# A change to a kernel

A Trainium2 kernel in raw Bass. Each change is traced through the code before it is run; then its result is given, and at the end why.

## The inputs

From the reference program:

~~~python
D_MODEL = 2048
BATCH = 1
SEQ = 512
DEPTH = 1
DEC_BATCH = 8
DEC_SEQ = 4
PAST_LEN = 2048
PAGE_SIZE = 128
MIX_WIDTH = D_MODEL
MLA_WIDTH = MIX_WIDTH // 2
CMLP_WIDTH = MIX_WIDTH - MLA_WIDTH
V_HEAD = 128
MLA_HEADS = MLA_WIDTH // V_HEAD
QK_NOPE = 128
QK_ROPE = 64
Q_RANK = 512
KV_RANK = 256
CHUNK = 128
CMLP_GW = 128
CMLP_GROUPS = CMLP_WIDTH // CMLP_GW
D_IN = Q_RANK + KV_RANK + QK_ROPE + 2 * CMLP_WIDTH
MEM_LEN = 256
MEM_HEADS = 4
MEM_HD = 128
MEM_INNER = MEM_HEADS * MEM_HD
D_FF = 4 * D_MODEL
Q_BLOCK = 128
ROPE_THETA = 10000.0
EPS = 1e-6
MLA_SCALE = (QK_NOPE + QK_ROPE) ** -0.5
kernel_name = 'hymba_mla_chunkmlp_decoder_step'
~~~

The reference program's inputs, by name, type and shape:

~~~text
x_prompt: float32 [1, 512, 2048]
x_sample: float32 [8, 4, 2048]
cache_kv_latent: float32 [1, 160, 128, 256]
cache_k_rope: float32 [1, 160, 128, 64]
cache_mem_k: float32 [1, 8, 256, 4, 128]
cache_mem_v: float32 [1, 8, 256, 4, 128]
page_table: int32 [8, 16]
mem_prompt: float32 [1, 256, 2048]
norm_mix_g: float32 [1, 2048]
w_in: float32 [1, 2048, 2880]
q_norm_g: float32 [1, 512]
w_q_up: float32 [1, 512, 1536]
kv_norm_g: float32 [1, 256]
w_uk: float32 [1, 256, 8, 128]
w_uv: float32 [1, 256, 8, 128]
v_norm_g: float32 [1, 1024]
w_spatial: float32 [1, 8, 128, 128]
b_spatial: float32 [1, 8, 128]
attn_out_g: float32 [1, 1024]
cmlp_out_g: float32 [1, 1024]
w_out: float32 [1, 2048, 2048]
norm_mem_g: float32 [1, 2048]
mem_in_g: float32 [1, 2048]
w_mem_q: float32 [1, 2048, 512]
w_mem_k: float32 [1, 2048, 512]
w_mem_v: float32 [1, 2048, 512]
w_mem_o: float32 [1, 512, 2048]
norm_ffn_g: float32 [1, 2048]
w_ffn_up: float32 [1, 2048, 8192]
w_ffn_down: float32 [1, 8192, 2048]
final_norm_g: float32 [2048]
~~~

## The kernel

This version passes the check below. Parts that the changes do not touch are left out, as marked.

~~~python
from contextlib import ExitStack
import concourse.bass as bass
from concourse import mybir
F32 = mybir.dt.float32
F32R = mybir.dt.float32r
I32 = mybir.dt.int32
ALU = mybir.AluOpType
ACT = mybir.ActivationFunctionType
AX = mybir.AxisListType.X
P = 128
D = 2048
KD = D // P
NP, NB, TS = 512, 8, 4
NS = NB * TS
TOK = NP + NS
HALF = TOK // 2
HEADS, ROPE, RT = 8, 64, 2
PAST, PAGE = 2048, 128
PAGES = PAST // PAGE
QUART = PAGES // 4
MEM, MH = 256, 4
MB = MEM // P
FFN_CHUNKS, CHUNK_TILES = 8, 8
EPS = 1e-6
MLA_SCALE = float((128 + ROPE) ** -0.5)
MEM_SCALE = float(128 ** -0.5)
PASSES = ((0, 0), (0, 1), (1, 0))
Z_Q, Z_KV, Z_PE, Z_V, Z_U, Z_TILES = 0, 4, 6, 7, 15, 23
U_IN, U_MEMK, U_MEMV = 0, 46, 54
U_QUP, U_KV, U_OUT, U_MEMQ, U_MEMO, U_FFN = 62, 68, 72, 104, 112, 120
UNITS = U_FFN + FFN_CHUNKS * 32
# ... lines 32 to 41 left out
GAINS = {}
# ... lines 43 to 48 left out
C_ID, C_ONE, C_COS, C_SIN = 0, 128, 256, 256 + TOK
C_CAUSAL = C_SIN + TOK
C_TRIL = C_CAUSAL + 128
C_BLOCK = C_TRIL + 128
C_NEW = C_BLOCK + NS
N_CONST = C_NEW + NB * NS
class Chain:
    def __init__(self, eng, sem):
        self.eng, self.sem, self.n, self.loop = eng, sem, 0, None
    def __call__(self, ins):
        ins.then_inc(self.sem, 1)
        self.n += 1
        self.eng.wait_ge(self.sem, self.n if self.loop is None else self.loop + self.n)
    def enter(self, i, per):
        self.base, self.per, self.n0 = self.n, per, self.n
        self.loop, self.n = i * per + self.base, 0
# ... lines 65 to 71 stand in the diff
        ARENA = 16512
        del arena
        at_end = [ARENA]
        def place(name, shape, dt, at):
            size = 4
            for s in shape[1:]:
                size *= s
            assert at % 32 == 0 and at + size <= 229344, (name, at, size)
            return nc.alloc_sbuf_tensor_at(name, shape, dt, offset=at)
        def fixed(name, shape, dt=F32):
            t = place(name, shape, dt, at_end[0])
            size = 4
            for s in shape[1:]:
                size *= s
            at_end[0] += (size + 31) // 32 * 32
            return t
        def sem(name):
            return ctx.enter_context(nc.semaphore(name))
        RAW = fixed("raw", [P, 4, 8, 128])
# ... lines 91 to 99 stand in the diff
        PES = fixed("k_rope_sample", [ROPE, NS])
        KNAT = fixed("latent_sample_rows", [NS, RT * 128])
        HM = fixed("head_max", [P, 4])
        HN = fixed("head_bias", [P, 4])
        HS = fixed("head_sum", [P, 4])
# ... lines 105 to 118 stand in the diff
        T = TOK * 4
        XG = place("xg", [P, 2, KD, TOK], F32R, TB)
        Z = place("z", [P, Z_TILES, TOK], F32, TB + 32 * T)
        X = place("x", [P, KD, TOK], F32, TB + 32 * T)
# ... lines 123 to 131 left out
        KVH = place("latent_split", [P, 2, RT, TOK], F32R, TB + 50176)
        PEH = place("k_rope_split", [P, 2, NP], F32R, TB + 58880)
        VT = place("v_rows", [P, 4, 1024], F32, TB)
        VTS = place("v_rows_sample", [NS, 1024], F32, TB + 16384)
        Q = place("q_heads", [P, 12, TOK], F32, TB + 60 * T)
# ... lines 137 to 143 stand in the diff
        VH = place("v_head_split", [P, 2, 4, 128], F32R, TB + 24576)
        NAT = place("page_rows", [P, PAGES, 256], F32, TB + 28672)
        PTH = []
        off = 45056
# ... lines 148 to 154 stand in the diff
        QM = place("mem_q", [P, MH, TOK], F32, TB + 48 * T)
        QMH = [place(f"mem_q_split{s}", [P, 2, NP], F32R, TB + 113152 + 4096 * s) for s in range(2)]
        PTM = place("mem_probs_t", [P, 2, MB, NP], F32R, TB + 121344)
        KMR = place("mem_k_raw", [P, MH, MEM], F32, TB + 129536)
# ... lines 159 to 161 left out
        CK = place("cache_k_sb", [P, NB, MH, MEM], F32, TB)
        CV = place("cache_v_sb", [P, NB, MB, 512], F32, TB + 32768)
# ... lines 164 to 167 left out
        PSUM = ctx.enter_context(nc.psum_tensor("psum", [P, 8, 512], F32))
        ident, ones = C[:, C_ID:C_ID + 128], C[:, C_ONE:C_ONE + 128]
        P_AT = (0, 128, 384, 768)
        ld_c, ld_g, ld_m, ld_sp, ld_uk, ld_uv, ld_x2, ld_mk, ld_ck, ld_pg = [
# ... lines 172 to 178 stand in the diff
        vch = sem("vector_steps")
        xg_hi, xg_lo = sem("split_hi"), sem("split_lo")
        sq, added, stat_sum, root, rstd = [sem(n) for n in "squared added squares_summed rooted rstd_ready".split()]
        eps_ok = sem("eps_ready")
        m_scaled, m_hi, m_lo = sem("mem_scaled"), sem("mem_hi"), sem("mem_lo")
        q_n, kv_n, pe_n, v_n = sem("q_normed"), sem("latent_normed"), sem("k_rope_ready"), sem("v_normed")
        gelu = sem("gelu_done")
        pj_hi, pj_lo = sem("proj_hi"), sem("proj_lo")
        tr, tr_out = sem("transposed"), sem("transposed_out")
# ... lines 188 to 200 stand in the diff
        msc, mnb, mex, mpn, mpt, mpth, mptl, mpv, mo = [
            sem(n) for n in ("mem_scored mem_bias_ready mem_exp mem_probs_ready mem_probs_t mem_probs_t_hi "
                             "mem_probs_t_lo mem_valued mem_head_out").split()]
        cs = sem("mem_sample_pe")
        cd = sem("mem_sample_dve")
        ca = sem("mem_sample_act")
        oh, olo = sem("mem_out_hi"), sem("mem_out_lo")
        fsq = sem("ffn_squared")
        ks_ok, half_used, sum_ok = sem("sample_latents_kept"), sem("unit_half_used"), sem("residual_squares_summed")
        h_lo = sem("ffn_hidden_lo")
# ... lines 211 to 249 stand in the diff
            sp.wait_ge(st_y, 64)
        @block.gpsimd
        def _(pool):
            pool.sem_inc(w_lo, 4)
            with pool.Fori(0, UNITS // 4) as i:
                for s in range(4):
                    pool.wait_ge(w_hi, i * 4 + (s + 1))
                    nc.gpsimd.tensor_tensor(HL[s % 2][:, 1, :, :], RAW[:, s, :, :], HL[s % 2][:, 0, :, :].bitcast(F32),
                                            ALU.subtract).then_inc(w_lo, 1)
# ... lines 259 to 264 stand in the diff
            act.dma_start(C[:, :], consts).then_inc(ld_c, 16)
            act.dma_start(MR[:, :, :], mem_t).then_inc(ld_m, 16)
            act.dma_start(PTAB[:, :], pages).then_inc(ld_pg, 16)
            act.dma_start(WT[:, :, :], w_sp_t).then_inc(ld_sp, 16)
            act.dma_start(W4[:, :, :], w_sp_4).then_inc(ld_sp, 16)
            act.dma_start(BS[:, :, :], b_sp).then_inc(ld_sp, 16)
            def hi(n):
                act.wait_ge(ld_w[n % 4], 16 * (n // 4 + 1))
                if n >= 2:
                    act.wait_ge(w_used, n - 1)
                nc.scalar.copy(HL[n % 2][:, 0, :, :], RAW[:, n % 4, :, :]).then_inc(w_hi, 1)
            def hi_loop(i, k, first, per=4):
                n = first + k
                act.wait_ge(ld_w[n % 4], (i * (per // 4) + (n // 4 + 1)) * 16)
                act.wait_ge(w_used, i * per + (n - 1))
                nc.scalar.copy(HL[n % 2][:, 0, :, :], RAW[:, n % 4, :, :]).then_inc(w_hi, 1)
            def square(name, k, src, w=TOK):
                if k == 0:
# ... lines 283 to 285 left out
                    nc.scalar.activation(ACC[:, 0:w], src, ACT.Square).then_inc(sq, 1)
# ... lines 287 to 291 left out
                nc.scalar.activation(TMP[k % 2][:, 0:w], src, ACT.Square).then_inc(sq, 1)
            def sqrt(name, dst, bank, width, w, free):
# ... lines 294 to 296 left out
                if w == TOK:
                    src = PSUM[:, bank:bank + 2, 0:HALF]
                    out = dst[:, :].rearrange("p (a n) -> p a n", a=2)
                else:
                    src, out = PSUM[:, bank, 0:w], dst[:, 0:w]
                nc.scalar.activation(out, src, ACT.Sqrt, bias=EPSC[:, 0:1], scale=1.0 / width).then_inc(root, 1)
            act.wait_ge(ld_g, 16)
            for k in range(KD):
                act.wait_ge(ld_x[k // 4], 16)
                nc.scalar.activation(XG[:, 0, k, :], X[:, k, :], ACT.Copy, scale=G[:, k:k + 1]).then_inc(xg_hi, 1)
# ... lines 307 to 358 left out
            def proj_hi(dst, src, ready, value):
                act.wait_ge(ready, value)
                nc.scalar.copy(dst, src).then_inc(pj_hi, 1)
# ... lines 362 to 369 left out
            act.dma_start(kv_t, Z[:, Z_KV:Z_KV + RT, :]).then_inc(st_out, 16)
            act.dma_start(pe_t, Z[0:ROPE, Z_PE, :]).then_inc(st_out, 16)
# ... lines 372 to 377 left out
            act.dma_start(WUK[:, :, :], w_uk_t).then_inc(ld_uk, 16)
# ... lines 379 to 393 left out
            sqrt("c", RX, 6, 1024, TOK, [(kv_n, 2)])
            for n in range(66, 72):
                hi(n)
            act.wait_ge(qabs_out, 2)
# ... lines 398 to 406 stand in the diff
                        last = nc.scalar.activation(PR[:, P_AT[qb]:P_AT[qb] + n], PSUM[:, qb, 0:n], ACT.Exp,
# ... lines 408 to 421 stand in the diff
                    act.wait_ge(pvs, NB + 1)
                nc.scalar.copy(XG[:, 0, k, :], Z[:, Z_U + k, :]).then_inc(a_hi, 1)
            act.wait_ge(uvs_out, 1)
            for k in range(8):
                square("a", k, Q[:, k, :])
            sqrt("a", RX, 6, 1024, TOK, [(c_n, 8)])
            hi(74)
            for k in range(8):
                act.wait_ge(a_n, k + 1)
                nc.scalar.copy(XG[:, 0, 8 + k, :], Q[:, k, :]).then_inc(a_hi, 1)
            act.wait_ge(a_lo, 16)
            act.dma_start(X[:, :, :], x_t).then_inc(ld_x2, 16)
# ... lines 434 to 442 left out
            def split_hi(name, first):
                for k in range(KD):
                    act.wait_ge(w_used, first)
                    act.wait_ge(t_out, {"x2": G_MEMQ, "x3": G_FFN}[name])
                    nc.scalar.activation(XG[:, 0, k, :], X[:, k, :], ACT.Copy,
                                         scale=G[:, GAINS[name] + k:GAINS[name] + k + 1]).then_inc(xg_hi, 1)
            split_hi("x2", U_MEMQ)
            act.wait_ge(ld_mk, 32)
            nc.scalar.copy(KMH[:, 0, :, :], KMR[:, :, :]).then_inc(kmh, 1)
            hi(106)
            nc.scalar.copy(VMH[:, 0, :, :], VMR[:, :, :]).then_inc(kmh, 1)
# ... lines 454 to 460 left out
            for h in range(MH):
# ... lines 462 to 464 left out
                nc.scalar.copy(QMH[h % 2][:, 0, :], QM[:, h, 0:NP]).then_inc(qmh, 1)
                act.wait_ge(mnb, h + 1)
                for qb in range(4):
                    last = nc.scalar.activation(PM[:, qb, :], PSUM[:, qb, 0:MEM], ACT.Exp, bias=HN[:, qb:qb + 1],
                                                scale=MEM_SCALE, accum_out=HS[:, qb:qb + 1])
                last.then_inc(mex, 1)
                for mb in range(MB):
                    act.wait_ge(mpt, 2 * h + mb + 1)
                    nc.scalar.copy(PTM[:, 0, mb, :], PSUM[:, 4 + mb, :]).then_inc(mpth, 1)
            act.wait_ge(cd, 3)
            nc.scalar.activation(PMS[:, 0:256], PMS[:, 0:256], ACT.Exp, scale=MEM_SCALE).then_inc(ca, 1)
            for k in range(MH):
                act.wait_ge(cd, 6)
                nc.scalar.copy(OMH[:, 0, k, :], QM[:, k, :]).then_inc(oh, 1)
# ... lines 479 to 507 left out
        def _(dve):
            step = Chain(dve, vch)
            tt, ts, stt = nc.vector.tensor_tensor, nc.vector.tensor_scalar, nc.vector.scalar_tensor_tensor
# ... lines 511 to 564 left out
            def rope(t):
# ... lines 566 to 653 left out
            for j in range(2, 12):
                q_out(j)
                if j == 5:
                    invert("c", RX)
                    for k in range(8):
                        g = GAINS["c"] + k
                        stt(Z[:, Z_U + k, :], Z[:, Z_U + k, :], G[:, g:g + 1], RX[:, :], ALU.mult, ALU.mult)\
                            .then_inc(c_n, 1)
            dve.wait_ge(t_out, G_QUP + 12)
            dve.wait_ge(st_out, 48)
            for h in range(4):
                dve.wait_ge(sc, h + 1)
                g = G_KV + h
                nc.vector.tensor_copy(KK[:, h, :], PSUM[:, 2 * (g % 2), :]).then_inc(t_out, 1)
            for j in range(2):
                rope(Q[:, 8 + j, :]).then_inc(q_ready, 1)
                dve.wait_ge(q_ready, j + 1)
            for kb in range(4):
                dve.wait_ge(sc, 5 + kb)
                g = G_KV + 4 + kb
                nc.vector.tensor_copy(VV[:, kb, 0:512], PSUM[:, 2 * (g % 2), :]).then_inc(t_out, 1)
            for j in range(2, 4):
                rope(Q[:, 8 + j, :]).then_inc(q_ready, 1)
                dve.wait_ge(q_ready, j + 1)
            for h in range(4, 8):
                dve.wait_ge(sc, 9 + h - 4)
                g = G_KV + 8 + h - 4
                nc.vector.tensor_copy(KK[:, h, :], PSUM[:, 2 * (g % 2), :]).then_inc(t_out, 1)
            for kb in range(4):
                dve.wait_ge(sc, 13 + kb)
# ... lines 684 to 690 left out
            for h in range(HEADS):
                src = Q[ROPE * (h % 2):ROPE * (h % 2) + ROPE, 8 + h // 2, NP:TOK].rearrange("p (b t) -> p b t", b=NB)
                last = nc.vector.tensor_copy(QRS[:, :, h, :], src)
            step(last)
            nc.vector.memset(PTH[3][:, 0, 0:128].bitcast(F32), 0.0)
            step(nc.vector.memset(PTH[3][:, 1, 0:128].bitcast(F32), 0.0))
            dve.wait_ge(qabs_out, 2)
            dve.wait_ge(t_out, G_KV + 16)
            def stage_qk(h, pair, hp, link):
                r = slice(ROPE * hp, ROPE * hp + ROPE)
# ... lines 701 to 781 stand in the diff
                tt(XG[:, 1, k, :], Z[:, Z_U + k, :], XG[:, 0, k, :].bitcast(F32), ALU.subtract).then_inc(a_lo, 1)
            dve.wait_ge(uvs, 1)
            nc.vector.tensor_copy(Q[:, 0:HEADS, NP:TOK], PSUM[:, 4, 0:HEADS * NS].rearrange("p (h s) -> p h s", h=HEADS))\
                .then_inc(uvs_out, 1)
            accumulate("a")
            invert("a", RX)
            for k in range(8):
                g = GAINS["a"] + k
                stt(Q[:, k, :], Q[:, k, :], G[:, g:g + 1], RX[:, :], ALU.mult, ALU.mult).then_inc(a_n, 1)
            for k in range(8):
                dve.wait_ge(a_hi, 9 + k)
                tt(XG[:, 1, 8 + k, :], Q[:, k, :], XG[:, 0, 8 + k, :].bitcast(F32), ALU.subtract).then_inc(a_lo, 1)
            def residual_loop(first_g, done, units_per_pair, trips, tiles=2):
                with dve.Fori(0, trips) as i:
                    step.enter(i, 2 * tiles)
                    for k in range(tiles):
# ... lines 798 to 801 left out
                        tt(x2, x2, banks(g), ALU.add).then_inc(t_out, 1)
# ... lines 803 to 812 left out
            dve.sem_inc(sum_ok, 1)
            split_lo("x2", 16)
            dve.wait_ge(kmh, 1)
            tt(KMH[:, 1, :, :], KMR[:, :, :], KMH[:, 0, :, :].bitcast(F32), ALU.subtract).then_inc(kml, 1)
            dve.wait_ge(kmh, 2)
            tt(VMH[:, 1, :, :], VMR[:, :, :], VMH[:, 0, :, :].bitcast(F32), ALU.subtract).then_inc(kml, 1)
            invert("x2", RX)
            for h in range(MH):
                g = G_MEMQ + h
                dve.wait_ge(w_used, U_MEMQ + 2 * h + 2)
                tt(two(QM[:, h, :]), banks(g), two(RX[:, :]), ALU.mult).then_inc(t_out, 1)
            for h in range(MH):
# ... lines 825 to 829 left out
                ts(HN[:, :], HM[:, :], -MEM_SCALE, None, ALU.mult).then_inc(mnb, 1)
# ... lines 831 to 846 left out
            ts(MDG[:, 0:128], ident, MQ[:, 0:1], None, ALU.mult).then_inc(cd, 1)
# ... lines 848 to 853 left out
            tt(MXM[:, 256:384], PMS[:, 0:128], PMS[:, 128:256], ALU.add).then_inc(cd, 1)
# ... lines 855 to 860 left out
            nc.vector.tensor_copy(QM[:, :, NP:TOK].rearrange("p h (b t) -> p h b t", b=NB),
                                  PSUM[:, 5, 0:128].rearrange("p (b h t) -> p h b t", b=NB, h=MH)).then_inc(cd, 1)
            for k in range(MH):
                dve.wait_ge(oh, k + 1)
                tt(OMH[:, 1, k, :], QM[:, k, :], OMH[:, 0, k, :].bitcast(F32), ALU.subtract).then_inc(olo, 1)
            step(nc.vector.memset(ACC[:, :], 0.0))
            residual_loop(G_MEMO, ((half_used, 7), (w_used, U_MEMO + 1)), 1, 8)
            dve.sem_inc(sum_ok, 1)
            split_lo("x3", 32)
            invert("x3", RX)
            with dve.Fori(0, FFN_CHUNKS) as c:
                with dve.Fori(0, CHUNK_TILES // 2) as p:
                    for t in range(2):
# ... lines 874 to 877 left out
                        stt(two(TMP[0][:, :]), banks(g), 0.0, two(RX[:, :]), ALU.max, ALU.mult).then_inc(t_out, 1)
# ... lines 879 to 881 left out
                        ts(hh, hs, 1.0, None, ALU.mult).then_inc(h_lo, 1)
                        dve.wait_ge(h_lo, j * 2 + 1)
                        tt(H[:, 1, bass.ds(p * 2 + t, 1), :], hs, hh.bitcast(F32), ALU.subtract).then_inc(h_lo, 1)
                with dve.Fori(0, 4) as p:
                    for t in range(4):
                        g = G_FFN + CHUNK_TILES + t
                        xs = X[:, bass.ds(p * 4 + t, 1), :].rearrange("p a (b n) -> p (a b) n", b=2)
                        dve.wait_ge(w_used, c * 32 + p * 4 + (U_FFN + 16 + t + 1))
                        tt(xs, xs, banks(g), ALU.add).then_inc(t_out, 1)
            accumulate("x4")
            invert("x4", RX)
            for k in range(KD):
                g = GAINS["x4"] + k
                stt(X[:, k, :], X[:, k, :], G[:, g:g + 1], RX[:, :], ALU.mult, ALU.mult).then_inc(y_ok, 1)
# ... lines 896 to 904 stand in the diff
                    for half in range(2):
                        last = mm(PSUM[:, s + half, 0:HALF], HL[slot][:, wp, blk, :],
                                  src[:, xp, k, HALF * half:HALF * (half + 1)],
                                  start=start and n == 0, stop=stop and n == 2)
                return last
            def wide_tile(g, n, i=None, per=0, tiles=0, ready=None):
# ... lines 911 to 914 left out
                for half in range(2):
                    pe.wait_ge(w_lo, n + half + 5 if i is None else i * per + (n + half + 5))
# ... lines 917 to 946 left out
            def mem_k(h):
                g = G_MEMK + h
                pe.wait_ge(t_out, g - 1)
                for half in range(2):
                    n = U_MEMK + 2 * h + half
                    pe.wait_ge(w_lo, n + 5)
# ... lines 953 to 1015 left out
            for j in range(12):
                g, n = G_QUP + j, U_QUP + j // 2
                pe.wait_ge(t_out, g - 1)
                if j % 2 == 0:
                    pe.wait_ge(w_lo, n + 5)
# ... lines 1021 to 1027 left out
            for group in range(2):
                n = U_KV + 2 * group
                pe.wait_ge(w_lo, n + 5)
                for h in range(4):
# ... lines 1032 to 1037 left out
                    last.then_inc(sc, 1)
                pe.wait_ge(sc, 8 * group + 4)
                pe.sem_inc(w_used, 1)
                pe.wait_ge(w_lo, n + 6)
                for kb in range(4):
                    g = G_KV + 8 * group + 4 + kb
                    pe.wait_ge(t_out, g - 1)
                    for k in range(RT):
                        for n3, (wp, xp) in enumerate(PASSES):
                            last = mm(PSUM[:, 2 * (g % 2), :], KVH[:, xp, k, 128 * kb:128 * kb + 128],
                                      HL[(n + 1) % 2][:, wp, 4 * k:4 * k + 4, :],
                                      start=k == 0 and n3 == 0, stop=k == RT - 1 and n3 == 2)
                    last.then_inc(sc, 1)
                pe.wait_ge(sc, 8 * group + 8)
                pe.sem_inc(w_used, 1)
            pe.wait_ge(ld_uk, 16)
            pe.wait_ge(t_out, G_KV)
            for r in range(RT):
                for h in range(HEADS):
                    last = mm(PSUM[:, 4 + r, NS * h:NS * h + NS], WUK[:, h, 128 * r:128 * r + 128], Q[:, h, NP:TOK],
                              start=True, stop=True)
# ... lines 1059 to 1114 stand in the diff
                        for n3, (vp, pp) in enumerate(PASSES):
# ... lines 1116 to 1125 stand in the diff
                for r in range(RT):
                    last = mm(PSUM[:, 4, NS * h:NS * h + NS], WUV[:, r, 128 * h:128 * h + 128], OL[:, r, h, :],
                              start=r == 0, stop=r == RT - 1)
            last.then_inc(uvs, 1)
            pe.wait_ge(h_out, HEADS + 1)
            sum_squares("a", 6)
            wide_tile(G_OUT, U_OUT, ready=(a_lo, 0))
            wide_tile(G_OUT + 1, U_OUT + 2)
# ... lines 1134 to 1178 left out
            nc.tensor.transpose(PSUM[:, 4, 0:128], MXM[:, 0:128], ident).then_inc(cs, 1)
            pe.wait_ge(cd, 2)
            mm(PSUM[:, 4, 128:256], ones, MDG[:, 0:128], start=True, stop=True).then_inc(cs, 1)
            pe.wait_ge(cd, 4)
            mm(PSUM[:, 4, 256:384], ones, MXM[:, 256:384], start=True, stop=True).then_inc(cs, 1)
# ... lines 1184 to 1228 left out
def kernel(x_prompt, x_sample, cache_kv_latent, cache_k_rope, cache_mem_k, cache_mem_v, page_table, mem_prompt,
# ... lines 1230 to 1265 left out
    w_stream = np.concatenate(stream, 0)
# ... lines 1267 to 1270 left out
    gains = np.concatenate([a(g).reshape(-1, P) for g in (norm_mix_g, q_norm_g, kv_norm_g, v_norm_g, attn_out_g,
                                                          cmlp_out_g, norm_mem_g, mem_in_g, norm_ffn_g,
                                                          final_norm_g)], 0).T
    consts = np.zeros((P, N_CONST), np.float32)
    consts[:, C_ID:C_ID + 128] = np.eye(P)
    consts[:, C_ONE:C_ONE + 128] = 1.0
    half = ROPE // 2
    pos = np.concatenate([np.arange(NP), np.tile(PAST + np.arange(TS), NB)]).astype(np.float32)
    inv = np.float32(10000.0) ** (-np.arange(half, dtype=np.float32) / np.float32(half))
    ang = pos[None, :] * inv.astype(np.float32)[:, None]
    cos, sin = np.cos(ang).astype(np.float32), np.sin(ang).astype(np.float32)
    consts[:, C_COS:C_COS + TOK] = np.concatenate([cos] * 4, 0)
    consts[:, C_SIN:C_SIN + TOK] = np.concatenate([-sin, sin, -sin, sin], 0)
    r = np.arange(P)
    consts[:, C_CAUSAL:C_CAUSAL + 128] = np.where(r[None, :] <= r[:, None], 0.0, -3e38)
# ... lines 1286 to 1295 stand in the diff
    wsp = a(w_spatial)[0]
    ins = {
        "w_stream": w_stream,
        "x_t": columns(x_all),
        "mem_t": columns(a(mem_prompt)[0]),
        "gains": gains,
        "consts": consts,
        "w_sp_t": wsp.transpose(2, 0, 1),
        "w_sp_4": np.tile(wsp[:, :TS, :TS].transpose(2, 0, 1), (NB, 1, NB)),
# ... lines 1305 to 1312 stand in the diff
        "mem_v_p": a(cache_mem_v)[0].reshape(NB, MB, P, MH * P).transpose(2, 0, 1, 3),
    }
    nc = bacc.Bacc("TRN2", target_bir_lowering=False, num_devices=1)
    arrays, args = {}, []
    for name, v in ins.items():
        v = np.ascontiguousarray(v)
        arrays[f"in_{name}"] = v
        args.append(nc.dram_tensor(f"in_{name}", v.shape, mybir.dt.from_np(v.dtype), kind="ExternalInput").ap())
    for i, shape in enumerate(_OUTS):
# ... lines 1322 to 1325 left out
    def rows(t):
# ... lines 1327 to 1334 left out
~~~

## The check

Each version is built for the chip and then run in the instruction-level simulator with its race detector on. The run must end, and the outputs must be finite and agree with the reference within bounds. A version can fail by a data race, a semaphore race, a deadlock, NaN or inf, wrong values, a read of memory that it has not written, or a refusal by the build. The simulator fills memory that was never written with NaN and refuses most reads of bytes that still belong to an earlier tile. The race detector takes semaphore waits and drains, with what follows from them, as order. Queue order serves between TensorE's matmuls and transposes, except in the row-tile case below; on another engine it does not order a compute instruction's write after an earlier compute instruction's read, whatever the distance. It also counts as data races, when nothing orders them, two engines on one PSUM bank and 32-partition quadrant, reads included; two matmuls from different row tiles of one tiling mode into one bank and quadrant; and two Pool instructions in which different Q7 cores both read or both write the same 16 partitions, the cores being counted from each operand's start partition. A wait on an engine's compute instruction covers its earlier compute instructions. Most reads of SBUF or PSUM bytes last written under another tensor's name are refused, padding included.

## Change 1, to the kernel above

~~~diff
--- before.py
+++ after.py
@@ -65,7 +65,7 @@
     def leave(self, trips):
         assert self.n == self.per, (self.n, self.per)
         self.loop, self.n = None, self.base + trips * self.per
-def trunk(nc, w_stream, x_t, mem_t, gains, consts, w_sp_t, w_sp_4, b_sp, w_uk_t, w_uv_p, pool_t, rope_t, pool_n,
+def trunk(nc, w_stream, x_t, mem_t, gains, consts, w_sp_t, w_sp_4, b_sp, w_uk_t, w_uv_p, pool_t, pool_n,
           pages, mem_k_t, mem_v_p, y_t, kv_t, pe_t, mk_t, mv_p, cv_t):
     with ExitStack() as ctx:
         arena = ctx.enter_context(nc.sbuf_tensor("arena", [P, 53200], F32))
@@ -91,9 +91,12 @@
         HL = [fixed(f"hl{s}", [P, 2, 8, 128], F32R) for s in range(2)]
         C = fixed("consts_sb", [P, N_CONST])
         G = fixed("gains_sb", [P, N_GAINS])
+        S_AT = at_end[0]
         RX = fixed("rstd_x", [P, TOK])
         TMP = [fixed(f"square{s}", [P, TOK]) for s in range(2)]
         ACC = fixed("square_sum", [P, TOK])
+        S = place("sample_scores", [NS, PAST + NS], F32, S_AT)
+        assert S_AT + (PAST + NS) * 4 <= at_end[0]
         QAS = fixed("q_abs_sample", [P, RT, NB, HEADS, TS])
         QRS = fixed("q_rope_sample", [ROPE, NB, HEADS, TS])
         KS = fixed("latent_sample", [P, RT, NS])
@@ -105,14 +108,13 @@
         HR = fixed("head_rsum", [P, 4])
         QA = fixed("q_abs_batch", [P, RT, NS])
         QR = fixed("q_rope_batch", [ROPE, NS])
-        MX = fixed("sample_max", [P, NS])
-        MQ = fixed("sample_max_col", [P, 1])
-        DG = fixed("sample_max_diag", [NS, NS])
-        MBC = fixed("sample_max_row", [P, NS])
-        SN = fixed("new_scores", [NS, NS])
-        PN = fixed("new_probs", [NS, NS])
-        SS = fixed("sample_sum", [P, NS])
-        RS = fixed("sample_rsum", [P, NS])
+        SMX = fixed("sample_quarter_max", [NS, 8])
+        SM = fixed("sample_max", [NS, 1])
+        SB = fixed("sample_bias", [NS, 1])
+        SS = fixed("sample_sum", [NS, 1])
+        SR = fixed("sample_rsum", [NS, 1])
+        PNT = fixed("new_probs_t", [NS, NS])
+        MQ = fixed("mem_sample_max_col", [P, 1])
         EPSC = fixed("eps", [P, 1])
         PTAB = fixed("page_ids", [1, NB * PAGES], I32)
         TB = at_end[0]
@@ -137,7 +139,8 @@
         KK = place("k_heads", [P, HEADS, NP], F32, TB + 63552)
         VV = place("v_heads", [P, 4, 1024], F32, TB + 79936)
         PR = place("probs", [P, 1280], F32, TB + 96320)
-        KT = place("page_cols", [P, 2, QUART, 384], F32, TB)
+        KT = [place(f"page_cols{q}", [P, QUART, 384], F32, at)
+              for q, at in enumerate((TB, TB + 6144, ARENA, ARENA + 6144))]
         QH = place("q_head_split", [P, 2, NP], F32R, TB + 12288)
         QRH = place("q_rope_head_split", [P, 2, NP], F32R, TB + 16384)
         KH = place("k_head_split", [P, 2, NP], F32R, TB + 20480)
@@ -148,7 +151,8 @@
         for kb, w in enumerate((512, 384, 256, 256)):
             PTH.append(place(f"probs_t{kb}", [P, 2, w], F32R, TB + off))
             off += 8 * w
-        PS = place("sample_probs", [P, PAGES, NS], F32, TB + 56320)
+        PST = place("sample_probs_t", [P, PAGES, NS], F32, TB + 56320)
+        SO = place("sample_latent_rows", [NS, RT * 128], F32, ARENA + 12288)
         WUK = place("w_uk_sb", [P, HEADS, 256], F32, TB + 55 * T)
         WUV = place("w_uv_sb", [P, RT, 1024], F32, TB + 55 * T)
         OL = place("latent_out_sample", [P, RT, HEADS, NS], F32, TB + 55 * T + 8192)
@@ -172,7 +176,7 @@
             sem(f"loaded_{n}") for n in "consts gains mem spatial w_uk w_uv x_again mem_kv mem_cache page_ids".split()]
         ld_x = [sem(f"loaded_x{c}") for c in range(4)]
         ld_w = [sem(f"loaded_unit_slot{s}") for s in range(4)]
-        ld_kt = [sem(f"loaded_page_cols{s}") for s in range(2)]
+        ld_kt = [sem(f"loaded_page_cols{q}") for q in range(4)]
         ld_nat = sem("loaded_page_rows")
         w_hi, w_lo, w_used = sem("unit_hi"), sem("unit_lo"), sem("unit_used")
         t_out = sem("tile_evacuated")
@@ -188,13 +192,14 @@
         mix, mix_out, mask_ok = sem("mixed"), sem("mixed_out"), sem("spatial_masked")
         q_ready, qabs, qabs_out = sem("q_ready"), sem("q_abs_done"), sem("q_abs_out")
         c_n = sem("c_normed")
-        stg, sc, nb, ex, pn = [sem(n) for n in
-                               "head_staged head_scored head_bias_ready head_exp head_probs_ready".split()]
+        stg_qk, stg_v, sc, nb, ex, pn = [
+            sem(n) for n in ("head_qk_staged head_v_staged head_scored head_bias_ready head_exp "
+                             "head_probs_ready").split()]
         pt, pt_hi, pt_lo, pv, h_out = [sem(n) for n in "probs_t probs_t_hi probs_t_lo head_valued head_out".split()]
-        qst, sn, kt_used, smx, mxt, dg, bc, ssub, sex, ssum, pvs, ol = [
-            sem(n) for n in ("sample_q_staged sample_scored page_cols_used sample_max_ready sample_max_t "
-                             "sample_diag sample_max_bc sample_shifted sample_exp sample_sum_ready sample_valued "
-                             "sample_out").split()]
+        qst, kt_used, s_max, s_out, sn, s_bias, sex, s_t, pst, pvs, s_rows, s_cols, ol = [
+            sem(n) for n in ("sample_q_staged quarter_scored quarter_max quarter_out new_keys_scored "
+                             "sample_bias_ready sample_exp sample_probs_transposed sample_probs_t_ready sample_valued "
+                             "sample_rows_ready sample_cols_done sample_out").split()]
         uvs, uvs_out = sem("sample_heads_done"), sem("sample_heads_out")
         a_n, a_hi, a_lo = sem("a_normed"), sem("merge_hi"), sem("merge_lo")
         kmh, kml, qmh, qml = sem("mem_kv_hi"), sem("mem_kv_lo"), sem("mem_q_hi"), sem("mem_q_lo")
@@ -211,39 +216,43 @@
         y_ok = sem("y_ready")
         st_out, st_y, st_mk = sem("stored_small"), sem("stored_y"), sem("stored_mem_kv")
         block = ctx.enter_context(nc.Block())
-        FIRST_UNITS = U_OUT + 4
         @block.sync
         def _(sp):
+            def load_unit(n, s, after):
+                sp.wait_ge(w_lo, after)
+                sp.dma_start(RAW[:, s, :, :], w_stream[bass.ds(n, 1), :, :, :].rearrange("a p b n -> (a p) b n"))\
+                    .then_inc(ld_w[s], 16)
             def load_units(first, n):
                 with sp.Fori(0, n // 4) as i:
                     for s in range(4):
-                        sp.wait_ge(w_lo, i * 4 + (first + s - 4 + 1 + 4))
-                        sp.dma_start(RAW[:, s, :, :], w_stream[bass.ds(i * 4 + (first + s), 1), :, :, :]
-                                     .rearrange("a p b n -> (a p) b n")).then_inc(ld_w[s], 16)
-            load_units(0, FIRST_UNITS)
+                        load_unit(i * 4 + (first + s), s, i * 4 + (first + s + 1))
+            load_units(0, U_OUT)
+            for s in range(2):
+                load_unit(U_OUT + s, s, U_OUT + s + 1)
             sp.wait_ge(ld_pg, 16)
             sp.wait_ge(w_used, U_KV)
+            sp.wait_ge(w_lo, U_OUT + 2 + 4)
             def page_ids(b, first):
                 return [sp.value_load(PTAB[0:1, bass.ds(b * PAGES + first + g, 1)], min_val=0,
                                       max_val=pool_n.shape[0] - 1) for g in range(QUART)]
             with sp.Fori(0, NB) as b:
                 for q in range(4):
-                    if q == 2:
-                        for first in range(0, PAGES, QUART):
-                            ids = page_ids(b, first)
-                            if first == 0:
-                                sp.wait_ge(pvs, b + 1)
-                            for g, pid in enumerate(ids):
-                                sp.dma_start(NAT[:, first + g, :], pool_n[bass.ds(pid, 1), :, :]
-                                             .rearrange("a p n -> (a p) n")).then_inc(ld_nat, 16)
                     ids = page_ids(b, q * QUART)
                     sp.wait_ge(kt_used, b * 4 + (q + 1))
                     for g, pid in enumerate(ids):
-                        sp.dma_start(KT[:, q % 2, g, 0:256], pool_t[bass.ds(pid, 1), :, :]
-                                     .rearrange("a p n -> (a p) n")).then_inc(ld_kt[q % 2], 16)
-                        sp.dma_start(KT[0:ROPE, q % 2, g, 256:384], rope_t[bass.ds(pid, 1), :, :]
-                                     .rearrange("a p n -> (a p) n")).then_inc(ld_kt[q % 2], 16)
-            load_units(FIRST_UNITS, UNITS - FIRST_UNITS)
+                        sp.dma_start(KT[q][:, g, :], pool_t[bass.ds(pid, 1), :, :].rearrange("a p n -> (a p) n"))\
+                            .then_inc(ld_kt[q], 16)
+                for first in range(0, PAGES, QUART):
+                    ids = page_ids(b, first)
+                    if first == 0:
+                        sp.wait_ge(pvs, b + 1)
+                    for g, pid in enumerate(ids):
+                        sp.dma_start(NAT[:, first + g, :], pool_n[bass.ds(pid, 1), :, :]
+                                     .rearrange("a p n -> (a p) n")).then_inc(ld_nat, 16)
+            sp.wait_ge(kt_used, 4 * NB + 4)
+            for s in range(2, 4):
+                load_unit(U_OUT + s, s, U_OUT + s + 1)
+            load_units(U_OUT + 4, UNITS - U_OUT - 4)
             for c in range(4):
                 sp.wait_ge(y_ok, 4 * c + 4)
                 sp.dma_start(y_t[:, 4 * c:4 * c + 4, :], X[:, 4 * c:4 * c + 4, :]).then_inc(st_y, 16)
@@ -259,6 +268,7 @@
         @block.scalar
         def _(act):
             act.sem_inc(fsq, 1)
+            act.sem_inc(pst, 1)
             act.dma_start(G[:, :], gains).then_inc(ld_g, 16)
             for c in range(4):
                 act.dma_start(X[:, 4 * c:4 * c + 4, :], x_t[:, 4 * c:4 * c + 4, :]).then_inc(ld_x[c], 16)
@@ -398,9 +408,14 @@
             act.dma_start(WUV[:, :, :], w_uv_p).then_inc(ld_uv, 16)
             hi(72)
             hi(73)
+            act.wait_ge(c_n, 8)
             with act.Fori(0, HEADS // 2) as i:
                 for hp in range(2):
                     h = i * 2 + hp
+                    def quarter_out(q):
+                        act.wait_ge(kt_used, h * 4 + (q + 5))
+                        nc.scalar.copy(S[:, 512 * q:512 * q + 512], PSUM[0:NS, 4 + q % 2, :]).then_inc(s_out, 1)
+                    quarter_out(0)
                     act.wait_ge(nb, h + 1)
                     for qb in range(4):
                         n = (qb + 1) * 128
@@ -408,14 +423,20 @@
                                                     bias=HN[:, qb:qb + 1], scale=MLA_SCALE,
                                                     accum_out=HS[:, qb:qb + 1])
                     last.then_inc(ex, 1)
+                    for q in range(1, 4):
+                        quarter_out(q)
+                    act.wait_ge(s_bias, h + 1)
+                    act.wait_ge(s_out, h * 4 + 4)
+                    nc.scalar.activation(S[:, :], S[:, :], ACT.Exp, bias=SB[:, :], scale=MLA_SCALE,
+                                         accum_out=SS[:, :]).then_inc(sex, 1)
                     for kb in range(4):
                         w = NP - 128 * kb
                         act.wait_ge(pt, h * 4 + (kb + 1))
                         lo = 0 if kb < 3 else 128
                         nc.scalar.copy(PTH[kb][:, 0, lo:lo + w], PSUM[:, kb, 128 * kb:NP]).then_inc(pt_hi, 1)
-                    act.wait_ge(ssub, h + 1)
-                    nc.scalar.activation(PS[:, :, :], PS[:, :, :], ACT.Exp, scale=MLA_SCALE).then_inc(sex, 1)
-                    nc.scalar.activation(PN[:, :], PN[:, :], ACT.Exp, scale=MLA_SCALE).then_inc(sex, 1)
+                    act.wait_ge(s_t, h + 1)
+                    nc.scalar.copy(PST[:, :, :], PSUM[:, 4, :].rearrange("p (g q) -> p g q", g=PAGES))
+                    nc.scalar.copy(PNT[:, :], PSUM[0:NS, 5, 0:NS]).then_inc(pst, 1)
             for k in range(8):
                 if k == 0:
                     act.wait_ge(c_n, 8)
@@ -701,81 +722,80 @@
                 sq_, sr = Q[:, bass.ds(h, 1), 0:NP], Q[r, bass.ds(pair + 8, 1), 0:NP]
                 sk = KK[:, bass.ds(h, 1), :]
                 for dst, src in ((QH[:, 0:1, :], sq_), (QRH[r, 0:1, :], sr), (KH[:, 0:1, :], sk)):
-                    link(ts(dst, src, 1.0, None, ALU.mult))
+                    last = ts(dst, src, 1.0, None, ALU.mult)
+                link(last)
                 for dst, hi_part, src in ((QH[:, 1:2, :], QH[:, 0:1, :], sq_), (QRH[r, 1:2, :], QRH[r, 0:1, :], sr),
                                           (KH[:, 1:2, :], KH[:, 0:1, :], sk)):
-                    link(tt(dst, src, hi_part.bitcast(F32), ALU.subtract))
+                    last = tt(dst, src, hi_part.bitcast(F32), ALU.subtract)
+                last.then_inc(stg_qk, 1)
             def stage_v(h, link):
                 src = VV[:, :, bass.ds(h * 128, 128)]
                 link(ts(VH[:, 0, :, :], src, 1.0, None, ALU.mult))
                 return tt(VH[:, 1, :, :], src, VH[:, 0, :, :].bitcast(F32), ALU.subtract)
+            def stage_sample(b):
+                ts(QA[:, :, :], QAS[:, :, bass.ds(b, 1), :, :].rearrange("p r a h t -> p r (a h t)"), 1.0, None,
+                   ALU.mult)
+                ts(QR[:, :], QRS[:, bass.ds(b, 1), :, :].rearrange("p a h t -> p (a h t)"), 1.0, None,
+                   ALU.mult).then_inc(qst, 1)
             stage_qk(0, 0, 0, step)
-            stage_v(0, step).then_inc(stg, 1)
+            stage_sample(0)
+            stage_v(0, step).then_inc(stg_v, 1)
             causal = C[:, C_CAUSAL:C_CAUSAL + 128]
-            def sample_out(b):
-                dve.wait_ge(pvs, b + 2)
-                step(nc.vector.reciprocal(RS[:, :], PSUM[:, 7, 0:NS]))
-                for r in range(RT):
-                    last = tt(OL[:, r, :, bass.ds(b * TS, TS)],
-                              PSUM[:, 7, 64 + 32 * r:96 + 32 * r].rearrange("p (h t) -> p h t", h=HEADS),
-                              RS[:, :].rearrange("p (h t) -> p h t", h=HEADS), ALU.mult)
-                last.then_inc(ol, 1)
-            PER = 44
+            PER = 18
             with dve.Fori(0, HEADS // 2) as i:
                 step.enter(i, PER)
                 for hp in range(2):
                     h = i * 2 + hp
-                    dve.wait_ge(sn, h + 1)
-                    ts(QA[:, :, :], QAS[:, :, bass.ds(h, 1), :, :].rearrange("p r a h t -> p r (a h t)"), 1.0, None,
-                       ALU.mult)
-                    ts(QR[:, :], QRS[:, bass.ds(h, 1), :, :].rearrange("p a h t -> p (a h t)"), 1.0, None,
-                       ALU.mult).then_inc(qst, 1)
+                    nxt, pair = (h + 1, i) if hp == 0 else ((h + 1) % HEADS, (i + 1) % (HEADS // 2))
+                    def quarter_max(q):
+                        dve.wait_ge(s_out, h * 4 + (q + 1))
+                        nc.vector.reduce_max(SMX[:, q:q + 1], S[:, 512 * q:512 * q + 512], AX).then_inc(s_max, 1)
                     dve.wait_ge(sc, h + 17)
                     for qb in range(4):
                         d = PSUM[:, qb, 128 * qb:128 * qb + 128]
-                        step(tt(d, d, causal, ALU.add))
+                        last = tt(d, d, causal, ALU.add)
+                    step(last)
                     for qb in range(4):
-                        step(nc.vector.reduce_max(HM[:, qb:qb + 1], PSUM[:, qb, 0:128 * (qb + 1)], AX))
+                        last = nc.vector.reduce_max(HM[:, qb:qb + 1], PSUM[:, qb, 0:128 * (qb + 1)], AX)
+                    step(last)
                     ts(HN[:, :], HM[:, :], -MLA_SCALE, None, ALU.mult).then_inc(nb, 1)
-                    nxt, pair = (h + 1, i) if hp == 0 else ((h + 1) % HEADS, (i + 1) % (HEADS // 2))
+                    quarter_max(0)
                     stage_qk(nxt, pair, 1 - hp, step)
-                    if hp == 1:
-                        sample_out(i * 2)
-                    dve.wait_ge(sn, h + 2)
-                    step(nc.vector.tensor_reduce(MX[:, :], PSUM[:, 4, :].rearrange("p (g q) -> p q g", g=PAGES), AX,
-                                                 ALU.max))
-                    step(tt(SN[:, :], PSUM[0:NS, 5, 0:NS],
-                            C[0:NS, bass.ds(h * NS + C_NEW, NS)], ALU.add))
-                    tt(MX[0:NS, :], MX[0:NS, :], SN[:, :], ALU.max).then_inc(smx, 1)
+                    quarter_max(1)
                     dve.wait_ge(ex, h + 1)
                     step(nc.vector.reciprocal(HR[:, :], HS[:, :]))
                     for qb in range(4):
                         p_ = PR[:, P_AT[qb]:P_AT[qb] + 128 * (qb + 1)]
                         last = ts(p_, p_, HR[:, qb:qb + 1], None, ALU.mult)
                     last.then_inc(pn, 1)
-                    dve.wait_ge(mxt, h + 1)
-                    step(nc.vector.reduce_max(MQ[0:NS, :], PSUM[0:NS, 5, 128:256], AX))
-                    ts(DG[:, :], C[0:NS, C_ID:C_ID + NS], MQ[0:NS, 0:1], None, ALU.mult).then_inc(dg, 1)
+                    quarter_max(2)
+                    quarter_max(3)
+                    dve.wait_ge(sn, h + 1)
+                    step(tt(S[:, PAST:PAST + NS], PSUM[0:NS, 7, 256:256 + NS], C[0:NS, bass.ds(h * NS + C_NEW, NS)],
+                            ALU.add))
+                    dve.wait_ge(s_max, h * 4 + 4)
+                    step(nc.vector.reduce_max(SMX[:, 4:5], S[:, PAST:PAST + NS], AX))
+                    step(nc.vector.reduce_max(SM[:, :], SMX[:, 0:5], AX))
+                    ts(SB[:, :], SM[:, :], -MLA_SCALE, None, ALU.mult).then_inc(s_bias, 1)
+                    stage_sample(nxt)
                     for kb in range(4):
                         dve.wait_ge(pt_hi, h * 4 + (kb + 1))
                         lo = 0 if kb < 3 else 128
                         w = NP - 128 * kb
                         tt(PTH[kb][:, 1, lo:lo + w], PSUM[:, kb, 128 * kb:NP],
                            PTH[kb][:, 0, lo:lo + w].bitcast(F32), ALU.subtract).then_inc(pt_lo, 1)
-                    dve.wait_ge(bc, h + 1)
-                    step(nc.vector.tensor_copy(MBC[:, :], PSUM[:, 5, 256:288]))
-                    dve.wait_ge(pvs, h + 1)
-                    tt(PS[:, :, :], PSUM[:, 4, :].rearrange("p (g q) -> p g q", g=PAGES),
-                       MBC[:, :].rearrange("p (a q) -> p a q", a=1).to_broadcast([P, PAGES, NS]), ALU.subtract)
-                    tt(PN[:, :], SN[:, :], MBC[0:NS, :], ALU.subtract).then_inc(ssub, 1)
                     dve.wait_ge(pv, h + 1)
                     ts(Q[:, bass.ds(h, 1), 0:NP], PSUM[:, 6:7, :], 1.0, None, ALU.mult).then_inc(h_out, 1)
-                    stage_v(nxt, step).then_inc(stg, 1)
-                    dve.wait_ge(sex, h * 2 + 2)
-                    step(nc.vector.tensor_reduce(SS[:, :], PS[:, :, :].rearrange("p g q -> p q g"), AX, ALU.add))
-                    tt(SS[0:NS, :], SS[0:NS, :], PN[:, :], ALU.add).then_inc(ssum, 1)
-                    if hp == 1:
-                        sample_out(i * 2 + 1)
+                    stage_v(nxt, step).then_inc(stg_v, 1)
+                    dve.wait_ge(pvs, h + 2)
+                    step(nc.vector.reciprocal(SR[:, :], SS[:, :]))
+                    ts(SO[:, :], PSUM[0:NS, 7, 0:256], SR[:, :], None, ALU.mult).then_inc(s_rows, 1)
+                    dve.wait_ge(s_cols, h + 1)
+                    for r in range(RT):
+                        last = ts(OL[:, r, :, bass.ds(h * TS, TS)],
+                                  PSUM[:, 7, 320 + 32 * r:352 + 32 * r].rearrange("p (h t) -> p h t", h=HEADS),
+                                  1.0, None, ALU.mult)
+                    last.then_inc(ol, 1)
                 step.leave(HEADS // 2)
             for k in range(8):
                 dve.wait_ge(a_hi, k + 1)
@@ -896,9 +916,8 @@
         @block.tensor
         def _(pe):
             mm = nc.tensor.matmul
-            pe.sem_inc(kt_used, 2)
+            pe.sem_inc(kt_used, 4)
             pe.sem_inc(pvs, 1)
-            pe.sem_inc(sn, 1)
             def tile_block(g, slot, blk, src, k, start, stop):
                 s = 2 * (g % 2)
                 for n, (wp, xp) in enumerate(PASSES):
@@ -1059,56 +1078,49 @@
                 last.then_inc(qabs, 1)
             pe.wait_ge(qabs_out, 2)
             pe.wait_ge(t_out, G_KV + 16)
-            def sample_values(b):
-                pe.wait_ge(sex, b * 2 + 2)
-                pe.wait_ge(ssum, b + 1)
-                pe.wait_ge(ol, b + 1)
-                mm(PSUM[:, 7, 0:NS], ones, SS[:, :], start=True, stop=True)
-                pe.wait_ge(ld_nat, (b + 1) * (16 * PAGES))
-                for r in range(RT):
-                    dst = PSUM[:, 7, 64 + 32 * r:96 + 32 * r]
-                    for g in range(PAGES):
-                        mm(dst, NAT[:, g, 128 * r:128 * r + 128], PS[:, g, :], start=g == 0, stop=False)
-                    last = mm(dst, KNAT[:, 128 * r:128 * r + 128], PN[:, :], start=False, stop=True)
-                last.then_inc(pvs, 1)
+            def head_scores(hp, h1):
+                rows = slice(ROPE * hp, ROPE * hp + ROPE)
+                pe.wait_ge(stg_qk, h1)
+                for qb in range(4):
+                    w = max(256, 128 * (qb + 1))
+                    for n3, (qp, kp) in enumerate(PASSES):
+                        mm(PSUM[:, qb, 0:w], QH[:, qp, 128 * qb:128 * qb + 128], KH[:, kp, 0:w], start=n3 == 0,
+                           stop=False)
+                    for n3, (qp, kp) in enumerate(PASSES):
+                        last = mm(PSUM[:, qb, 0:w], QRH[rows, qp, 128 * qb:128 * qb + 128], PEH[rows, kp, 0:w],
+                                  start=False, stop=n3 == 2)
+                last.then_inc(sc, 1)
+            head_scores(0, 1)
             with pe.Fori(0, HEADS // 2) as i:
                 for hp in range(2):
                     h = i * 2 + hp
-                    rows = slice(ROPE * hp, ROPE * hp + ROPE)
-                    pe.wait_ge(stg, h + 1)
-                    pe.wait_ge(pt_lo, h * 4 + 1)
-                    for qb in range(4):
-                        w = max(256, 128 * (qb + 1))
-                        for n3, (qp, kp) in enumerate(PASSES):
-                            mm(PSUM[:, qb, 0:w], QH[:, qp, 128 * qb:128 * qb + 128], KH[:, kp, 0:w], start=n3 == 0,
-                               stop=False)
-                        for n3, (qp, kp) in enumerate(PASSES):
-                            last = mm(PSUM[:, qb, 0:w], QRH[rows, qp, 128 * qb:128 * qb + 128], PEH[rows, kp, 0:w],
-                                      start=False, stop=n3 == 2)
-                    last.then_inc(sc, 1)
-                    if hp == 1:
-                        sample_values(i * 2)
                     pe.wait_ge(qst, h + 1)
+                    pe.wait_ge(pst, h + 1)
                     for q in range(4):
-                        pe.wait_ge(ld_kt[q % 2], (h * 2 + (q // 2 + 1)) * (2 * 16 * QUART))
-                        for g in range(QUART):
-                            dst = PSUM[:, 4, NS * (QUART * q + g):NS * (QUART * q + g) + NS]
-                            for r in range(RT):
-                                mm(dst, KT[:, q % 2, g, 128 * r:128 * r + 128], QA[:, r, :], start=r == 0, stop=False)
-                            last = mm(dst, KT[0:ROPE, q % 2, g, 256:384], QR[:, :], start=False, stop=True)
-                        last.then_inc(kt_used, 1)
+                        pe.wait_ge(ld_kt[q], (h + 1) * (16 * QUART))
+                        if q >= 2:
+                            pe.wait_ge(s_out, h * 4 + (q - 1))
+                        dst = PSUM[0:NS, 4 + q % 2, :]
+                        for r in range(RT):
+                            mm(dst, QA[:, r, :], KT[q][:, :, 128 * r:128 * r + 128], start=r == 0, stop=False)
+                        mm(dst, QR[:, :], KT[q][0:ROPE, :, 256:384], start=False, stop=True).then_inc(kt_used, 1)
+                    pe.wait_ge(ol, h + 1)
                     for r in range(RT):
-                        mm(PSUM[0:NS, 5, 0:NS], KS[:, r, :], QA[:, r, :], start=r == 0, stop=False)
-                    mm(PSUM[0:NS, 5, 0:NS], PES[:, :], QR[:, :], start=False, stop=True).then_inc(sn, 1)
+                        mm(PSUM[0:NS, 7, 256:256 + NS], QA[:, r, :], KS[:, r, :], start=r == 0, stop=False)
+                    mm(PSUM[0:NS, 7, 256:256 + NS], QR[:, :], PES[:, :], start=False, stop=True).then_inc(sn, 1)
                     pe.wait_ge(pn, h + 1)
                     for kb in range(4):
                         for qb in range(kb, 4):
                             last = nc.tensor.transpose(PSUM[:, kb, 128 * qb:128 * qb + 128],
                                                        PR[:, P_AT[qb] + 128 * kb:P_AT[qb] + 128 * kb + 128], ident)
                         last.then_inc(pt, 1)
-                    pe.wait_ge(smx, h + 1)
-                    nc.tensor.transpose(PSUM[0:NS, 5, 128:256], MX[:, :], ident).then_inc(mxt, 1)
+                    pe.wait_ge(sex, h + 1)
+                    for g in range(PAGES):
+                        nc.tensor.transpose(PSUM[:, 4, NS * g:NS * g + NS], S[:, 128 * g:128 * g + 128],
+                                            ident[0:NS, 0:NS])
+                    nc.tensor.transpose(PSUM[0:NS, 5, 0:NS], S[:, PAST:PAST + NS], ident[0:NS, 0:NS]).then_inc(s_t, 1)
                     pe.wait_ge(h_out, h + 1)
+                    pe.wait_ge(stg_v, h + 1)
                     for kb in range(4):
                         pe.wait_ge(pt_lo, h * 4 + (kb + 2))
                         q0 = min(128 * kb, 256)
@@ -1116,10 +1128,17 @@
                             last = mm(PSUM[:, 6, q0:NP], VH[:, vp, kb, :], PTH[kb][:, pp, :],
                                       start=kb == 0 and n3 == 0, stop=kb == 3 and n3 == 2)
                     last.then_inc(pv, 1)
-                    pe.wait_ge(dg, h + 1)
-                    mm(PSUM[:, 5, 256:288], ones[0:NS, :], DG[:, :], start=True, stop=True).then_inc(bc, 1)
-                    if hp == 1:
-                        sample_values(i * 2 + 1)
+                    pe.wait_ge(pst, h + 2)
+                    pe.wait_ge(ld_nat, (h + 1) * (16 * PAGES))
+                    for g in range(PAGES):
+                        mm(PSUM[0:NS, 7, 0:256], PST[:, g, :], NAT[:, g, :], start=g == 0, stop=False)
+                    mm(PSUM[0:NS, 7, 0:256], PNT[:, :], KNAT[:, :], start=False, stop=True).then_inc(pvs, 1)
+                    head_scores(1 - hp, h + 2)
+                    pe.wait_ge(s_rows, h + 1)
+                    for r in range(RT):
+                        last = nc.tensor.transpose(PSUM[:, 7, 320 + 32 * r:352 + 32 * r],
+                                                   SO[:, 128 * r:128 * r + 128], ident[0:NS, 0:NS])
+                    last.then_inc(s_cols, 1)
             pe.wait_ge(ld_uv, 16)
             pe.wait_ge(ol, NB + 1)
             for h in range(HEADS):
@@ -1286,10 +1305,10 @@
     consts[:, C_TRIL:C_TRIL + 128] = r[:, None] <= r[None, :]
     s = np.arange(NS)
     consts[:NS, C_BLOCK:C_BLOCK + NS] = (s[:, None] // TS == s[None, :] // TS) & (s[:, None] % TS <= s[None, :] % TS)
-    new = np.full((NS, NB, HEADS, TS), -3e38, np.float32)
+    new = np.full((HEADS, TS, NB, NS), -3e38, np.float32)
     for b in range(NB):
         for k in range(TS):
-            new[b * TS + k, b, :, k:] = 0.0
+            new[:, k:, b, b * TS + k] = 0.0
     consts[:NS, C_NEW:C_NEW + NB * NS] = new.reshape(NS, -1)
     lat, rope = a(cache_kv_latent)[0], a(cache_k_rope)[0]
     n_pool = lat.shape[0]
@@ -1305,8 +1324,8 @@
         "b_sp": np.broadcast_to(a(b_spatial)[0][None], (P, 8, P)),
         "w_uk_t": uk.transpose(2, 1, 0),
         "w_uv_p": uv.reshape(RT, P, HEADS * P).transpose(1, 0, 2),
-        "pool_t": lat.reshape(n_pool, PAGE, RT, P).transpose(0, 3, 2, 1).reshape(n_pool, P, RT * PAGE),
-        "rope_t": rope.transpose(0, 2, 1),
+        "pool_t": np.concatenate([lat.reshape(n_pool, PAGE, RT, P).transpose(0, 3, 2, 1).reshape(n_pool, P, -1),
+                                  np.concatenate([rope.transpose(0, 2, 1)] * 2, 1)], 2),
         "pool_n": lat,
         "pages": a(page_table).astype(np.int32).reshape(1, -1),
         "mem_k_t": a(cache_mem_k)[0].transpose(3, 0, 2, 1),
~~~

### Trace

1. Hunks in order.
- `trunk` loses `rope_t`.
- `S` is placed over `RX`, `TMP` and `ACC`.
- `MX`, `DG`, `MBC`, `SN`, `PN`, `RS` go; `SMX`, `SM`, `SB`, `SR`, `PNT` come.
- `KT` becomes four buffers, two at `ARENA`; `PST` is renamed and `SO` sits at `ARENA + 12288`.
- `ld_kt` becomes four semaphores; the `stg_qk`, `stg_v`, `s_out`, `pst`, `s_rows`, `s_cols` group is new.
- Sync: units up to 73 load first, then pages, then units 74, 75 and the rest.
- Scalar: quarter copies, Exp over `S`, copies to `PST` and `PNT`.
- Vector: fewer `step` calls, `PER = 18`, quarter maxima, `SO`, `OL`.
- Tensor: `head_scores` pipelined, scores in banks 4 and 5, transposes, values in bank 7.
- Host: mask order changed, rope packed into `pool_t`.

2. `S` is (2048 + 32) * 4 = 8320 bytes and the four row buffers take 4 * 2176 = 8704, so it fits. Could `S` be written while `RX` or `TMP` is live? ACT waits `c_n` 8, then `kt_used` 5 for `quarter_out(0)`. PE reaches 5 only after `qst` 1, which DVE increments after all the rope calls. Later `square("a")` follows ACT's own `s_t` 8 wait, which covers PE's reads of `S`; DVE's reads are covered by `s_bias`.

3. `S` across heads. For h=1, `quarter_out(0)` overwrites columns 0..511. PE's transposes of head 0 are covered by ACT's `s_t` 1, and PE had waited `sex` 1 first. DVE's write to `S[:, PAST:PAST + NS]` at h=1 comes after its `pvs` 2 wait, which is after those transposes, and after `pt_hi`, which is behind the Exp. Exp itself waits `s_bias` and `s_out` h*4+4. That buffer is ordered.

4. Score banks. PE q=0 and q=1 fill banks 4 and 5; q=2 waits `s_out` h*4+1 and q=3 waits h*4+2. The next head's q=0 waits `pst` h+1 (ACT seeds 1), which is ACT's copy out of banks 4 and 5. Transposes into bank 4 wait `sex`, after all quarter copies. Each matmul gives 32 x 512 fp32, one bank. The moving operand is four runs of 128. Legal.

5. Bank 7. New-key scores at columns 256..287 wait `ol` h+1; its seed is not printed, though the final wait `NB + 1` with eight increments points to one. DVE reads them before `s_bias`, so they are read before `sex`, hence before the values matmuls. DVE reads columns 0..255 after `pvs` h+2. PE's transposes to 320..383 wait `s_rows` h+1, and DVE reads those after `s_cols`. PE touches banks 0..3 while DVE is on bank 7.

6. Banks 0..3. `head_scores(1 - hp, h + 2)` overwrites them after PE waited `pt_lo` h*4+2 up to h*4+5, the last residual read; ACT's read precedes through `pt_hi`. `stage_qk` runs once before the loop and eight times inside, so `stg_qk` reaches 9 and PE asks for 9 at h=7.

7. Count of `step` in one head: causal, `HM`, `stage_qk`, `HR`, new scores, two maxima, `stage_v`, `SR` = 9. Two heads give 18 = `PER`. `SMX` columns 0..3 are guarded by `s_max` h*4+4. `stage_sample(nxt)` overwrites `QA` after `sn` h+1, PE's last use.

8. Entry to the `KT` and `SO` region. Each `KT[q]` is 4 * 384 * 4 = 6144 bytes. `KT[2]` covers ARENA+0..6143 and `KT[3]` ARENA+6144..12287, so both lie on `RAW` slots 0..2 (4096 bytes per slot; `RAW` is the first `fixed` and so starts at ARENA). Sync waits `w_lo` 78 = 4 + 74 units, meaning the Pool residuals for units 72 and 73 are done, and Pool had waited `w_hi`. `hi(73)` needs `w_used` 72, reached after units 68..71. Entry is safe and does not deadlock. The first `SO` write is behind `pvs` 2, which is behind `ld_nat`, which Sync issued after that same wait.

9. Exit from the region. Is every aliased buffer dead when units 74 and 75 land? The code has `sp.wait_ge(kt_used, 4 * NB + 4)`, value 36 = 4 seeded + 32, reached when head 7's fourth quarter matmul is done. That closes `KT[0..3]`, and slot 2 (ARENA+8192..12287) touches only `KT[3]`. Slots 0 and 1 are refilled later still.

10. Slot 3 is ARENA+12288..16383, and `SO` is `[NS, RT * 128]` at ARENA+12288, 1024 bytes on partitions 0..31. `load_unit(U_OUT + 3, 3, U_OUT + 4)` waits `w_lo` 76, already met by 78, and writes `RAW[:, 3, :, :]` over exactly those bytes. What else has Sync waited for? In trip b=7, `sp.wait_ge(pvs, b + 1)` is 8: seed 1 plus heads 0..6. So head 7's `pvs` (value 9) is not covered.

11. Run head 7. PE raises `kt_used` to 36 near the start of its trip, then does new scores, probability transposes, `s_t`, attention values and the page values, then `pvs` 9. Only then does DVE run `ts(SO[:, :], PSUM[0:NS, 7, 0:256], SR[:, :], ...)` and increment `s_rows` to 8, and PE read `SO` for `s_cols` 8. Sync may start the DMA to slot 3 from `kt_used` 36 on. Neither DVE nor PE waits `ld_w[3]` there; ACT's `hi(75)` would, but it is past its loop. Nothing orders the DMA write with DVE's write or PE's read of `SO`.

12. Does head 6 escape? PE's head 7 quarters come after its own `s_rows` 7 wait and head 6's `SO` transposes, so `kt_used` 36 covers those. Only the last head is exposed. Besides the race, unit 75's first 1024 bytes on 32 partitions would probably be overwritten by `SO` before `hi(75)` reads them.

13. Remaining places. `ld_nat` (h+1)*256 matches 16 pages * 16. Each `ld_kt[q]` gets 4 * 16 per head against (h+1)*64. In `new[:, k:, b, b * TS + k]` rows are (head, t) and columns new tokens, matching `S` rows and `C_NEW + 32h`. `SO` rows (h, t) transpose to columns that `OL` reads as `(h t)`. `PNT` holds new tokens on its rows, matching `KNAT`.

14. Ranking: the fault of steps 10 and 11 is certain from the semaphore values. A clash in names or values would follow only after the unordered write itself. Forecast: the race detector reports the unit 75 DMA into `RAW` slot 3 against `SO` of head 7.

Verdict before the run: it fails with a data race (chance of passing: 4 in 100).

### Result

The version failed with a data race.

~~~text
RaceCondition: Single-core race (core 0)
WRITE(xg_79) without proper synchronization with prior op READ(q_head_split_103) which is PE instruction #3765, but this WRITE is only synchronized with PE instructions through #3763.
Prior Instruction I-5303 :  PE Matmult out=[dt.float32@psum_set:[[4096, 128], [1, 256]]] in=[dt.float32r@k_head_split_105_set+512:[[1024, 128], [1, 256]], dt.float32r@q_head_split_103_set:[[1024, 128], [1, 128]]] start_tensor_calc=False stop_tensor_calc=False tile_size=(128, 128) tile_position=(0, 0) 
Current Instruction I-1354 : ACT TensorCopy out=[dt.float32r@xg_79_set+2720:[[17408, 128], [1, 544]]] in=[dt.float32@z_80_set+10880:[[12512, 128], [1, 544]]]  update:S[merge_hi]++1
~~~

## Trying a fix

ACT's write of xg at element 2720 is `XG[:, 0, 5, :]`, bytes 10880 to 13055 past `TB`; `QH` starts at 12288. The PE read, #3765, is the first query block's second pass in the ninth `head_scores`, issued by `head_scores(1 - hp, h + 2)` at h=7. ACT waits `pvs` 9, whose increment precedes that call, so its coverage ends at #3763. The change's rotated call set this off. ACT must wait for that call's end: `sc` is 16 before the heads, then 9 more, so 25. DVE is already covered by `s_cols` 8. A similar slip stands in Sync: `kt_used` 36 precedes head 7's use of `SO`, yet releases unit 75 into `RAW` slot 3. `s_cols` 8 follows DVE's `SO` write and PE's last `SO` and `KT` reads, so it replaces that wait.

~~~diff
--- before.py
+++ after.py
@@ -250,5 +250,5 @@
                         sp.dma_start(NAT[:, first + g, :], pool_n[bass.ds(pid, 1), :, :]
                                      .rearrange("a p n -> (a p) n")).then_inc(ld_nat, 16)
-            sp.wait_ge(kt_used, 4 * NB + 4)
+            sp.wait_ge(s_cols, HEADS)
             for s in range(2, 4):
                 load_unit(U_OUT + s, s, U_OUT + s + 1)
@@ -442,4 +442,5 @@
                     act.wait_ge(c_n, 8)
                     act.wait_ge(pvs, NB + 1)
+                    act.wait_ge(sc, 16 + HEADS + 1)
                 nc.scalar.copy(XG[:, 0, k, :], Z[:, Z_U + k, :]).then_inc(a_hi, 1)
             act.wait_ge(uvs_out, 1)
~~~

`sc` 25 covers every matmul that reads `QH`, `QRH` and `KH`, and nothing leading to it needs ACT's merge copies. `s_cols` has no printed seed and gets one increment per head; 8 is reached without units 74 and 75, whose `hi` calls follow ACT's loop, so no deadlock is added. The counts agree with the other waits. The remaining risk is a second hidden race or a wrong value in lines left out, since this run stopped at one error. Chance of passing: 82 in 100.

The patched version passed the check.

The pass confirms the two waits together: no race is left and values agree. No run tested the Sync hunk alone, and the patched version was not run on a chip. For the check, `sc` 25 cures the reported race; the kept `pvs` wait adds nothing. Merge copies k=0 to 4 end below `QH` and now wait too. Unit 74, into slot 2, touches no `SO` byte, so its overlap with head 7 after `kt_used` 36 is given up needlessly.

## Why change 1 failed

The deciding rule comes from the check: a wait on an engine's compute instruction covers its earlier compute instructions, not later ones. Before the change the same `pvs` wait was enough, because each head's scores preceded its `sample_values` and none followed the last.

By the code, only a discarded score hangs on the reported pair: DVE never waits `sc` 25 in its loop, and later tiles restart the banks with `start=True`. The exposed `SO` bytes are a separate matter.

On a chip. Only the checker objects to this; by the code and the pages no harm to the result on a chip follows (not run).

The trace in hindsight. The forecast of a data race was right, but not the pair that it named. Step 14 expected "the race detector reports the unit 75 DMA into `RAW` slot 3 against `SO` of head 7"; the message names another pair. Step 6 counted the surplus ninth call but checked only banks and `stg_qk`. It did not ask who reuses the bytes of `QH`.

The `SO` fault of steps 10 and 11 stands by the printed waits, though no message shows it and no run isolated it. The patched version closes it with `sp.wait_ge(s_cols, HEADS)` ahead of units 74 and 75. Step 5 left the seed of `ol` open, since it is not printed; the pass fits a seed of 1, as all the waits on `ol` were met.

To carry over. When a loop is software-pipelined so that its last trip issues a surplus next-iteration stage, list that stage's operand buffers and check that each later reuse of their bytes is ordered after the stage's reads, by a wait of its own or through other waits.
